# A change to a kernel

A Trainium2 kernel in raw Bass. Each change is traced through the code before it is run; then its result is given, and at the end why.

## The inputs

From the reference program:

~~~python
D_MODEL = 1024
BATCH = 1
SEQ = 256
DEPTH = 1
N_META = 16
BLOCK = 128
PAD_FRONT = BLOCK - N_META
N_HEADS = 8
QK_NOPE = 64
QK_ROPE = 32
V_DIM = 64
Q_LORA = 256
KV_LORA = 128
ROPE_THETA = 10000.0
ATTN_SCALE = (QK_NOPE + QK_ROPE) ** -0.5
ATTN_WIDTH = N_HEADS * V_DIM
CONV_DIM = 512
CONV_GROUPS = 8
CONV_W = 3
MIX_WIDTH = ATTN_WIDTH + CONV_DIM
IN_COLS = Q_LORA + KV_LORA + QK_ROPE + 3 * CONV_DIM
SPLITS = [Q_LORA, Q_LORA + KV_LORA, Q_LORA + KV_LORA + QK_ROPE,
          Q_LORA + KV_LORA + QK_ROPE + CONV_DIM, Q_LORA + KV_LORA + QK_ROPE + 2 * CONV_DIM]
N_GROUPS = 4
EXPERTS_PER_GROUP = 8
N_EXPERTS = N_GROUPS * EXPERTS_PER_GROUP
TOP_K = 2
D_FF = 256
EPS = 1e-6
NEG_INF = -1e30
POOL_WIDTH = 512
POOL_WINDOWS = (2, 4, 8, 16)
N_POOL_GROUPS = len(POOL_WINDOWS)
POOL_GROUP = POOL_WIDTH // N_POOL_GROUPS
N_Q_HEADS = 8
N_KV_HEADS = 2
HEAD_DIM = 64
Q_GROUP = N_Q_HEADS // N_KV_HEADS
Q_WIDTH = N_Q_HEADS * HEAD_DIM
KV_WIDTH = N_KV_HEADS * HEAD_DIM
def setup_inputs(seed=0):
    out = dict(first_inputs(seed))
    for name, value in second_inputs(seed + 1).items():
        if name != "x":
            out[name + "_2"] = value
    return out
def setup_inputs(seed=0):
    import zlib
    import numpy as np
    out = dict(_drawn_inputs(seed))
    spreads = {}
    factors = {'b_group_router': 4.423,
     'b_expert_router': 2.716,
     'norm_mix_2': 3.51,
     'pool_scale_2': 4.219,
     'sink_2': 64.0,
     'norm_ffn_2': 8.0}
    for name, (base, spread) in spreads.items():
        noise = np.random.default_rng([zlib.crc32(name.encode()), seed]).standard_normal(out[name].shape)
        drawn = base * np.exp(spread * noise) if base else spread * noise
        out[name] = __import__('jax').numpy.asarray(drawn.astype(out[name].dtype))
    for name, factor in factors.items():
        out[name] = (out[name] * factor).astype(out[name].dtype)
    return out
~~~

## The kernel

This version passes the check below. Parts that the changes do not touch are left out, as marked.

~~~python
from contextlib import ExitStack
import concourse.bass as bass
from concourse import mybir
F32 = mybir.dt.float32
F32R = mybir.dt.float32r
I32 = mybir.dt.int32
ALU = mybir.AluOpType
ACT = mybir.ActivationFunctionType
AX = mybir.AxisListType
P = 128
D = 1024
DT = D // P
TOK = 256
NT = TOK // P
# ... lines 15 to 22 left out
ZA = QL + KVL + ROPE
CT = 512 // P
ATTN_SCALE = QKD ** -0.5
FILL = 7
GROUPS, PER_GROUP, EXPERTS, FF = 4, 8, 32, 256
CAP = 32
PAIRS = PER_GROUP // 4
ROUNDS = TOK // CAP
GU_SLOTS = DT
Q_SLOTS = GU_SLOTS + 4
LOOPED = GROUPS - 2
POOL_WINDOWS = (2, 4, 8, 16)
PAD = 8
HD = 64
FF2 = 2816
F2T = FF2 // P
SLOTS = 8
SLOT = 2048
WORK = 17408
B1 = 17
Q_SLOT = 4
SPLIT1 = 12
MOE_GROUP = PAIRS * Q_SLOTS
B2 = 21
FFN_SLOTS = 3 * F2T // 2
SH_GATE, SH_UP, SH_DOWN = B1 - 3, B1 - 2, B1 - 1
MOE_AT = B1 - 3
SHARED_GROUP = 1
SH_GATE_AT = MOE_AT
# ... lines 52 to 58 stand in the diff
AGAIN_AT = ASIDE_END + SLOTS
AGAIN_END = AGAIN_AT + AGAIN
ASIDE_FROM = WORK - ASIDE_WORK * SLOT
STREAM = B1 + GROUPS * MOE_GROUP + B2 + FFN_SLOTS
C_ID = 0
C_FREQ = C_ID + P
# ... lines 65 to 76 left out
V_GMIX = 0
V_GQ = V_GMIX + DT
# ... lines 79 to 81 left out
V_GCONV = V_GATT + CT
V_GFFN = V_GCONV + CT
V_GMIX2 = V_GFFN + DT
V_GFFN2 = V_GMIX2 + DT
V_PSC = V_GFFN2 + DT
# ... lines 87 to 97 left out
def two_blocks(nc, x, meta, consts, small, gains, positions, stream, out):
    ctx = ExitStack()
    with ctx:
# ... lines 101 to 104 left out
        ring = sb("ring", [P, SLOTS, SLOT])
        ring_r = nc.alloc_sbuf_tensor_at("ring_r", [P, SLOTS, SLOT], F32R, offset=nc.sbuf_base - 4 * SLOTS * SLOT)
        h = sb("h", [P, NT, D])
        cst = sb("cst", [P, CN])
        vec = sb("vec", [P, VN])
        gain = sb("gain", [P, D])
        stat = sb("stat", [P, 160])
# ... lines 112 to 124 stand in the diff
        yl = single[:, 3 * SLOT + D:4 * SLOT]
        HIGHS = 4
        w_hi = [single[:, b * SLOT:(b + 1) * SLOT] for b in range(HIGHS)]
        work_at = -(-nc.sbuf_base // 512) * 512
        work = nc.alloc_sbuf_tensor_at("work", [P, WORK], F32, offset=work_at)
        work_r = nc.alloc_sbuf_tensor_at("work_r", [P, WORK], F32R, offset=work_at)
# ... lines 131 to 141 left out
        ps = ctx.enter_context(nc.psum_tensor("ps", [P, 8, 512], F32))
# ... lines 143 to 151 left out
        xn = cut(NT + 1, D)
# ... lines 153 to 203 left out
        assert top[0] >= ASIDE_FROM + SLOT
# ... lines 205 to 226 left out
        ssb, msb, rsb = scol(2), scol(2), scol(2)
# ... lines 228 to 237 left out
        rs_sq, conv_scale = scol(3), scol(4)
        x_in, x1_in, out_st = sem("x_in"), sem("x1_in"), sem("out_st")
        const_in, const2_in, gain_in = sem("const_in"), sem("const2_in"), sem("gain_in")
        full = [sem(f"slot_full{i}") for i in range(SLOTS)]
        full2 = [sem(f"slot2_full{i}") for i in range(SLOTS)]
        used, split_used = sem("slots_used"), sem("split_used")
# ... lines 244 to 250 stand in the diff
            yp_ps yp_sb s2_ps nm2_done e2_done p2_done pt2_ps pt2_sb o2_ps o2_sb sig_done br_ps br_sb
            mg_done h3_ps h3_done f_ps fsg_done fh_sum fh_high fh_done facc_ps whi_done wlo_done o2_low yp_low mg_sum mg_high att_low cm_ps cm_sb sqs_done h4_done hg_done y_done""".split()
        s = {n: sem(n) for n in names}
        def is_aside(n):
            return ASIDE_AT <= n < ASIDE_END or AGAIN_AT <= n < AGAIN_END
        def aside_number(n):
            return n - ASIDE_AT - 1 if n < ASIDE_END else n - AGAIN_AT
        def ring_number(n):
            return n if n < ASIDE_AT else n - ASIDE if n < AGAIN_AT else n - ASIDE - AGAIN
        def ring_entry(r):
            return r if r < ASIDE_AT else r + ASIDE if r + ASIDE < AGAIN_AT else r + ASIDE + AGAIN
        def home(n):
            if not is_aside(n):
                return ring[:, ring_number(n) % SLOTS, :]
# ... lines 265 to 270 stand in the diff
            return work[:, at:at + SLOT]
# ... lines 272 to 277 stand in the diff
                eng.wait_ge(full[ring_number(n) % SLOTS], 16 * (ring_number(n) // SLOTS + 1))
        def count2(n):
            return 16 * (n // SLOTS + 2 + (1 if n % SLOTS < AGAIN else 0))
        def split_slot(k):
            if k < SPLIT1:
                n = k if k < Q_SLOT else k + 2
                return n % SLOTS, full[n % SLOTS], 16 * (n // SLOTS + 1)
            n = k - SPLIT1
            return place2(n), full2[n % SLOTS], count2(n)
        def split_columns(k, half):
            return slice(half * D, 4 * ZA if k < 2 and half else (half + 1) * D)
# ... lines 289 to 291 left out
        def split_high_half(act, k, half):
# ... lines 293 to 298 left out
            act.activation(w_hi[k % HIGHS][:, a], ring[:, place, a], ACT.Copy).then_inc(s["whi_done"], 1)
        def split_low_half(dve, k, half):
# ... lines 301 to 303 left out
            dve.tensor_tensor(ring_r[:, place, a], ring[:, place, a], w_hi[k % HIGHS][:, a].bitcast(F32), ALU.subtract
# ... lines 305 to 310 left out
        def entry_at(n):
            if n < MOE_AT or n > SH_DOWN_AT:
                return n
            shared = {SH_GATE_AT: SH_GATE, SH_UP_AT: SH_UP, SH_DOWN_AT: SH_DOWN}
            return shared[n] if n in shared else n + 3 - sum(at < n for at in shared)
        def place2(n):
            return ring_number(B1 + GROUPS * MOE_GROUP + n) % SLOTS
# ... lines 318 to 327 left out
        def gather_bank(t):
            return 4 + t // 2
        def attention_out(act, hp):
            act.wait_ge(s["o_ps"], 4 * (hp + 1))
            act.activation(mrg_hi[:, hp, :], ps[:, 6 + hp % 2, 0:TOK], ACT.Copy, scale=vec[:, V_GATT + hp:V_GATT + hp + 1])
            act.activation(sq[:, hp, :], ps[:, 6 + hp % 2, 0:TOK], ACT.Square).then_inc(s["sq_done"], 1)
        def attention_low(dve, hp):
            dve.wait_ge(s["sq_done"], CT + hp + 1)
            dve.scalar_tensor_tensor(mrg_lo[:, hp, :], ps[:, 6 + hp % 2, 0:TOK], vec[:, V_GATT + hp:V_GATT + hp + 1],
                                     mrg_hi[:, hp, :].bitcast(F32), ALU.mult, ALU.subtract).then_inc(s["att_low"], 1)
        def attention2_out(act, hp):
            act.wait_ge(s["o2_ps"], 4 * (hp + 1))
            act.activation(at_hi[:, hp, :], ps[:, 6 + hp % 2, 0:TOK], ACT.Copy).then_inc(s["o2_sb"], 1)
        def attention2_low(dve, hp):
            dve.wait_ge(s["o2_sb"], hp + 1)
            dve.tensor_tensor(at_lo[:, hp, :], ps[:, 6 + hp % 2, 0:TOK], at_hi[:, hp, :].bitcast(F32), ALU.subtract
# ... lines 344 to 364 left out
        def _(sp):
            sp.dma_start(cst[:, 0:C_FIRST], consts[:, 0:C_FIRST]).then_inc(const_in, 16)
            sp.dma_start(h[:, 0, :], x[0:P, :]).then_inc(x_in, 16)
            sp.dma_start(h[:, 1, :], x[P:TOK, :]).then_inc(x1_in, 16)
            sp.dma_start(vec[:, 0:V_RB], small[:, 0:V_RB]).then_inc(const_in, 16)
            for n in range(2):
# ... lines 371 to 377 stand in the diff
                    if n >= AGAIN_AT:
                        sp.wait_ge(used, aside[1] + n - AGAIN_AT + 1)
                    if n == aside[1]:
                        sp.wait_ge(s["o_ps"], 2 * HEADS)
                        sp.wait_ge(s["convg_done"], CT)
                    if n == aside[6]:
# ... lines 384 to 390 stand in the diff
                    sp.wait_ge(split_used, gone + 1)
                elif Q_SLOT + 2 <= gone < SPLIT1 + 2:
                    sp.wait_ge(split_used, gone - 2 + 1)
                elif gone >= 0:
                    sp.wait_ge(used, gone + 1)
                sp.dma_start(home(n), stream[entry_at(n)]).then_inc(full[ring_number(n) % SLOTS], 16)
            sp.wait_ge(s["rounds_done"], 1)
            rounds = sp.value_load(rounds_i[0:1, 0:1], min_val=1, max_val=ROUNDS)
# ... lines 399 to 405 stand in the diff
            sp.dma_start(gain[:], gains[:, 1, :]).then_inc(gain_in, 16)
            for n in range(B2 + FFN_SLOTS):
                if n < SLOTS:
                    sp.wait_ge(used, rounds * (GROUPS * MOE_GROUP) + (B1 + n - SLOTS + 1))
                else:
                    sp.wait_ge(split_used, SPLIT1 + n - SLOTS + 1)
                sp.dma_start(ring[:, place2(n), :], stream[B1 + GROUPS * MOE_GROUP + n]
                             ).then_inc(full2[n % SLOTS], 16)
            for i in range(NT):
                for n in range(2):
                    sp.wait_ge(s["y_done"], n + 1 if i == 0 else 2 * NT)
                    sp.dma_start(out[i * P:(i + 1) * P, n * 512:(n + 1) * 512], xn2[:, i, n * 512:(n + 1) * 512]
                                 ).then_inc(out_st, 16)
            sp.wait_ge(out_st, 16 * 2 * NT)
        @block.scalar
        def _(act):
            act.dma_start(meta_raw, meta).then_inc(x_in, 16)
            act.dma_start(pos_i[:], positions).then_inc(const_in, 16)
            act.wait_ge(s["init"], 1)
            act.activation(conv_scale[:, 0:1], conv_scale[:, 0:1], ACT.Copy)
            act.wait_ge(const_in, 48)
            for t in range(DT):
                act.wait_ge(s["turn_ps"], t + 1)
                act.activation(x_hi[:, t, :], ps[:, t, 0:COLS], ACT.Copy,
                               scale=vec[:, V_GMIX + t:V_GMIX + t + 1]).then_inc(s["turn_act"], 1)
# ... lines 431 to 433 left out
            act.wait_ge(x_in, 32)
            act.activation(xn[0:META, 0, :], meta_raw, ACT.Square, accum_out=ssx[0:META, 0:1])
            act.activation(xn[:, 1, :], h[:, 0, :], ACT.Square, accum_out=ssx[:, 1:2])
            act.wait_ge(x1_in, 16)
# ... lines 438 to 441 left out
            for i, m, _ in TILES:
                act.wait_ge(s["z_ps"], i + 1)
                rs = rsx[0:m, i:i + 1]
                act.activation(xn[0:m, i, 0:KVL], ps[0:m, i, QL:QL + KVL], ACT.Square, scale=rs, accum_out=ssz[0:m, i:i + 1])
                if i:
                    act.activation(xn[0:m, i, KVL:KVL + QL], ps[0:m, i, 0:QL], ACT.Square, scale=rs,
                                   accum_out=ssz[0:m, 2 + i:3 + i])
                q0 = 0 if i else QL
                act.activation(zt[0:m, i, q0:ZA], ps[0:m, i, q0:ZA], ACT.Copy, scale=rs).then_inc(s["z_sb"], 1)
            act.wait_ge(s["z_ps"], 4)
            act.activation(rs_row, ps[:, 6, 0:COLS], ACT.Copy).then_inc(s["z_sb"], 1)
# ... lines 453 to 457 left out
            def conv_gate(m):
# ... lines 459 to 461 left out
                act.activation(gct[:, m % 2, 0:TOK + 2], ps[:, conv_bank(m, 0), 0:TOK + 2], ACT.Copy).then_inc(s["gc_sb"], 1)
# ... lines 463 to 469 left out
            for f in range(QL // P):
                act.activation(cqT[:, f, :], ps[:, 1, f * TOK:(f + 1) * TOK], ACT.Copy,
                               scale=vec[:, V_GQ + f:V_GQ + f + 1]).then_inc(s["c_sb"], 1)
            act.wait_ge(s["t3_ps"], 2)
            act.activation(ckvT, ps[:, 2, 0:COLS], ACT.Copy, scale=vec[:, V_GKV:V_GKV + 1]).then_inc(s["c_sb"], 1)
            act.wait_ge(s["t3_ps"], 3)
            act.activation(kT[NOPE:QKD, :, :], ps[NOPE:QKD, 0, 0:COLS].unsqueeze(1).to_broadcast([ROPE, HEADS, COLS]),
                           ACT.Copy).then_inc(s["kr_sb"], 1)
# ... lines 478 to 480 left out
            for i in range(NT):
                act.wait_ge(s["q_ps"], i + 1)
                act.activation(qtok[:, i, :], two_banks(4 + 2 * i)[:, 0:HEADS * QKD], ACT.Copy).then_inc(s["q_sb"], 1)
# ... lines 484 to 489 left out
            for hp in range(0, HEADS // 2, 2):
                act.wait_ge(s["qt_ps"], hp + 1)
                act.activation(qT[0:QKD, 2 * hp:2 * hp + 2, :], ps[0:QKD, qt_bank(hp), :].rearrange("p (a b) -> p a b", b=TOK),
                               ACT.Copy).then_inc(s["qt_act"], 1)
            split_high(act, 7)
            def beside(u):
# ... lines 496 to 506 left out
                if u == 7:
                    act.wait_ge(s["conv_ps"], 3 * CT)
                    conv_square(3)
                    for m in range(CT):
                        act.activation(mrg_hi[:, CT + m, :], mrg[:, m, :], ACT.Copy,
                                       scale=vec[:, V_GCONV + m:V_GCONV + m + 1]).then_inc(s["mrg_high"], 1)
# ... lines 513 to 519 left out
            for u in range(2 * HEADS + 1):
                if u < 2 * HEADS:
                    nk = META + P if u % 2 == 0 else COLS
                    act.wait_ge(s["nm_done"], u + 1)
                    act.activation(pm1[:, u % 3, 0:nk], pm1[:, u % 3, 0:nk], ACT.Exp, bias=nmx[:, u:u + 1], scale=-1.0,
                                   accum_out=psum_[:, u:u + 1]).then_inc(s["e_done"], 1)
                if u:
# ... lines 527 to 531 left out
                    act.activation(pt1[:, w % 2, 0:full_k], ps[:, 3 + w % 2, 0:full_k], ACT.Copy)
                    act.activation(pt1[0:META, w % 2, full_k:full_k + P], ps[0:META, 3 + w % 2, full_k:full_k + P],
                                   ACT.Copy).then_inc(s["pt_sb"], 1)
                    if FILL <= w < FILL + 4 * NT and (w - FILL) % 2:
                        j = (w - FILL) // 2
                        act.wait_ge(s["cm_ps"], j + 1)
                        act.activation(cmix[:, j, :], ps[:, share_bank(j), :], ACT.Copy).then_inc(s["cm_sb"], 1)
                beside(u)
            attention_out(act, CT - 1)
            for i in range(NT):
                act.wait_ge(s["mix_done"], 2 * i + 2)
                act.activation(two_banks(2 * i), mix[:, i, :], ACT.Square, accum_out=ssa[:, i:i + 1]).then_inc(s["ss_done"], 1)
            for i in range(NT):
                act.wait_ge(s["h1_done"], 2 * i + 2)
                act.activation(two_banks(2 * i), h[:, i, :], ACT.Square, accum_out=ssb[:, i:i + 1]).then_inc(s["ss_done"], 1)
                if i == 0:
                    act.wait_ge(s["turn_ps"], 8 + 2)
                    for t in range(DT // 2):
                        act.activation(tT[:, t, 0:P], ps[:, 4, t * P:(t + 1) * P], ACT.Copy,
# ... lines 551 to 557 stand in the diff
            act.activation(route[:, 12, 0:NT], route[:, 12, 0:NT], ACT.Exp).then_inc(s["route_d"], 1)
            def shared_silu():
                act.wait_ge(s["sgu_ps"], NT)
                for i in range(NT):
                    act.activation(sg_s[:, i, :], ps[:, 3, i * FF:(i + 1) * FF], ACT.Silu, scale=rsb[:, i:i + 1]
                                   ).then_inc(s["ssg_done"], 1)
            def column_half(n):
# ... lines 565 to 570 left out
            def moe_group(it, first=False, ending=False):
                for t in (0, 1, 4, 5):
                    act.wait_ge(s["xg_ps"], it * (DT // 2) + (t // 2 + 1))
                    act.activation(xg[:, t, :], ps[:, gather_bank(t), (t % 2) * TOK:(t % 2 + 1) * TOK], ACT.Copy,
                                   scale=vec[:, V_GFFN + t:V_GFFN + t + 1]).then_inc(s["xg_act"], 1)
                if first:
                    act.wait_ge(s["rounds_done"], 1)
                    shared_silu()
                for p in range(PAIRS):
# ... lines 580 to 582 left out
                    act.activation(hid, ps[:, 5, 0:FF].rearrange("p (a b) -> p a b", b=P), ACT.Copy
                                   ).then_inc(s["hid_done"], 1)
                    for n in range(2):
                        act.wait_ge(s["y_ps"], it * (2 * PAIRS) + (2 * p + n + 1))
                        act.activation(yh[:, n * 512:(n + 1) * 512], ps[:, 6 + n, :], ACT.Copy,
                                       scale=wsl[:, p:p + 1]).then_inc(s["yh_done"], 1)
            for g in range(LOOPED):
# ... lines 590 to 593 left out
            with act.Fori(LOOPED, final) as it:
# ... lines 595 to 606 left out
            for t in range(DT):
                act.wait_ge(s["turn_ps"], 16 + t + 1)
                act.activation(u_hi[:, t, :], ps[:, t, 0:TOK], ACT.Copy,
                               scale=vec[:, V_GMIX2 + t:V_GMIX2 + t + 1]).then_inc(s["turn_act"], 1)
# ... lines 611 to 615 left out
            act.activation(row2, ps[:, 7, 0:TOK], ACT.Copy).then_inc(s["z2_sb"], 1)
# ... lines 617 to 621 left out
            for c in range(2):
                rows = slice((1 - c) * HD, (2 - c) * HD)
                last = act.activation(k2T[rows, c + 1, :], ps[rows, 1, 0:TOK], ACT.Copy)
            last.then_inc(s["k2_sb"], 1)
            def values_out():
                act.wait_ge(s["v2_ps"], 1)
                for i in range(NT):
                    for j in (0, 2):
                        last = act.activation(v2[:, i, :].rearrange("p (a j b) -> p a j b", j=3, b=HD)[:, :, j, :],
                                              ps[:, 6, i * P:(i + 1) * P].rearrange("p (a b) -> p a b", b=HD), ACT.Copy,
                                              scale=rsd[:, i:i + 1])
                last.then_inc(s["v2_sb"], 1)
            for u in range(2 * HEADS + 1):
# ... lines 635 to 641 left out
                if u:
                    w = u - 1
                    act.wait_ge(s["pt2_ps"], w + 1)
                    act.activation(pt2[:, w % 2, :], ps[:, 4 + w % 2, 0:TOK], ACT.Copy).then_inc(s["pt2_sb"], 1)
# ... lines 646 to 653 left out
            for m in range(4):
                act.wait_ge(s["yp_ps"], m + 1)
                act.activation(yp_hi[:, m, :], ps[:, (4, 5, 0, 1)[m], 0:TOK], ACT.Copy,
                               scale=vec[:, V_PSC + m:V_PSC + m + 1]).then_inc(s["yp_sb"], 1)
# ... lines 658 to 660 left out
            for m in range(DT):
# ... lines 662 to 664 left out
                act.activation(mg_hi[:, m, :], gate[:, m, 0:TOK], ACT.Copy).then_inc(s["mg_high"], 1)
# ... lines 666 to 673 left out
            for t in range(DT):
                act.wait_ge(s["turn_ps"], 24 + t + 1)
                act.activation(u_hi[:, t, :], ps[:, turned_bank(t), 0:TOK], ACT.Copy,
                               scale=vec[:, V_GFFN2 + t:V_GFFN2 + t + 1]).then_inc(s["turn_act"], 1)
# ... lines 678 to 683 left out
            for m in range(F2T):
# ... lines 685 to 687 left out
                if m == 0:
                    act.wait_ge(s["z2_ps"], 6)
                    act.activation(row2, ps[:, 3, 0:TOK], ACT.Copy).then_inc(s["z2_sb"], 1)
# ... lines 691 to 695 left out
                act.activation(fh_hi[:, m % 4, :], fh[:, m % 4, :], ACT.Copy).then_inc(s["fh_high"], 1)
# ... lines 697 to 701 left out
            def result(i, n):
# ... lines 703 to 705 left out
                act.activation(xn2[:, i, a], xn2[:, i, a], ACT.Copy, scale=rsf[:, i:i + 1]).then_inc(s["y_done"], 1)
# ... lines 707 to 713 left out
        def _(pool):
# ... lines 715 to 759 left out
            power(msm, rsm).then_inc(s["rsm_done"], 1)
# ... lines 761 to 764 left out
            pool.wait_ge(used, AGAIN_END)
            for a in (zp, win, k2T, v2):
                pool.memset(a, 0.0).then_inc(s["zpad_done"], 1)
            def half_mean(count, ss, ms):
                pool.wait_ge(s["ss_done"], count)
                pool.tensor_scalar(ms, ss, 1.0 / D, EPS, ALU.mult, ALU.add).then_inc(s["pool_step"], 1)
                steps[0] += 1
            def rstd_halves(count, ss, ms, ms2, rs):
                pool.wait_ge(s["ss_done"], count)
                pool.wait_ge(s["pool_step"], steps[0])
                pool.tensor_scalar(ms2, ss, 1.0 / D, ms, ALU.mult, ALU.add).then_inc(s["pool_step"], 1)
# ... lines 776 to 786 left out
            for c, w in enumerate(POOL_WINDOWS):
# ... lines 788 to 802 left out
                pool.tensor_tensor(dp[:, c, :], dp[:, c, :], zp[:, c, PAD:PAD + TOK], ALU.subtract).then_inc(s["dp_done"], 1)
# ... lines 804 to 812 left out
        def _(dve):
# ... lines 814 to 824 left out
            for t in range(DT):
                dve.wait_ge(s["turn_act"], t + 1)
                dve.scalar_tensor_tensor(x_lo[:, t, :], ps[:, t, 0:COLS], vec[:, V_GMIX + t:V_GMIX + t + 1],
                                         x_hi[:, t, :].bitcast(F32), ALU.mult, ALU.subtract).then_inc(s["turn_dve"], 1)
# ... lines 829 to 966 left out
            dve.wait_ge(s["rsm_done"], 1)
# ... lines 968 to 970 left out
            def mixed(i):
                for n in range(2):
                    j = 2 * i + n
                    dve.wait_ge(s["mix_ps"], j + 1)
                    dve.wait_ge(s["cms_done"], j + 1)
                    dve.scalar_tensor_tensor(mix[:, i, n * 512:(n + 1) * 512], ps[:, j, :], rsm[:, 2 * i:2 * i + 1],
                                             cmix[:, j, :], ALU.mult, ALU.add).then_inc(s["mix_done"], 1)
            def with_gain(i):
                dve.wait_ge(s["mix_done"], 2 * i + 2)
                dve.tensor_tensor(gmix[:, i, :], mix[:, i, :], gain[:], ALU.mult).then_inc(s["gmix_done"], 1)
            def added(i):
                dve.wait_ge(s["rs_done"], 1 + i + 1)
                dve.wait_ge(s["gmix_done"], i + 1)
                for n in range(2):
                    a = slice(n * 512, (n + 1) * 512)
                    dve.scalar_tensor_tensor(h[:, i, a], gmix[:, i, a], rsa[:, i:i + 1], h[:, i, a], ALU.mult, ALU.add
                                             ).then_inc(s["h1_done"], 1)
# ... lines 988 to 1014 left out
            for i in range(NT):
                dve.wait_ge(s["lg_ps"], i + 1)
                dve.wait_ge(s["rs_done"], 3 + i + 1)
                last = dve.scalar_tensor_tensor(logit[:, i, :], ps[:, i, 0:W], rsb[:, i:i + 1], vec[:, V_RB:V_RB + W],
# ... lines 1019 to 1022 left out
            dve.tensor_tensor(rt_(1, GROUPS), gl, wide(gmax, GROUPS), ALU.subtract).then_inc(s["route_a"], 1)
            link(dve.tensor_scalar(rt_(7, GROUPS), group, BIG, -BIG, ALU.mult, ALU.add))
            em = rt_(8, EXPERTS)
            link(dve.tensor_tensor(em.rearrange("p a (b c) -> p a b c", c=PER_GROUP),
                                   el.rearrange("p a (b c) -> p a b c", c=PER_GROUP),
                                   rt_(7, GROUPS).unsqueeze(3).to_broadcast([P, NT, GROUPS, PER_GROUP]), ALU.add))
            m1, h1 = first_max(em, 13, EXPERTS)
            link(dve.scalar_tensor_tensor(rt_(9, EXPERTS), h1, -2 * BIG, em, ALU.mult, ALU.add))
# ... lines 1031 to 1043 stand in the diff
            def weights_and_rounds():
                dve.wait_ge(s["route_b"], 1)
                link(dve.tensor_reduce(rt_(0, 1), rt_(1, GROUPS), AX.X, ALU.add))
                dve.wait_ge(s["route_d"], 1)
                link(dve.tensor_scalar(rt_(10, 1), rt_(12, 1), 1.0, None, ALU.add))
                link(dve.tensor_tensor(rt_(10, 1), rt_(10, 1), rt_(0, 1), ALU.mult))
                link(dve.reciprocal(rt_(10, 1), rt_(10, 1)))
# ... lines 1051 to 1059 left out
                link(dve.tensor_scalar(cnt[:, 5:6], cnt[:, 4:5], float(GROUPS), -1.0, ALU.mult, ALU.add))
                dve.tensor_copy(rounds_i[:], cnt[:, 4:6]).then_inc(s["rounds_done"], 1)
            def select(ranks):
                for i in range(NT):
                    last = dve.tensor_tensor(
                        halves(sel[:, i, :], CAP), ranks[:, i, :].unsqueeze(2).to_broadcast([P, PER_GROUP, CAP]),
                        cst[:, C_IOTA:C_IOTA + CAP].unsqueeze(1).to_broadcast([P, PER_GROUP, CAP]), ALU.is_equal)
# ... lines 1067 to 1073 stand in the diff
                    dve.wait_ge(s["sgu_ps"], 2 * NT)
                    dve.scalar_tensor_tensor(hs_tok[:, i, :], ps[:, 5, i * FF:(i + 1) * FF], rsb[:, i:i + 1], sg_s[:, i, :],
                                             ALU.mult, ALU.mult).then_inc(s["hs_done"], 1)
            def shared_rows():
                dve.wait_ge(s["hst_ps"], 1)
                dve.tensor_copy(hs, halves(ps[:, 5, :], TOK)).then_inc(s["hst_sb"], 1)
# ... lines 1080 to 1085 left out
            def moe_group(it, ranks=None, ahead=None, first=False, shared=False, ending=False):
                for t in (2, 6):
                    dve.wait_ge(s["xg_ps"], it * (DT // 2) + (t // 2 + 1))
                    dve.tensor_tensor(xg[:, t:t + 2, :], halves(ps[:, gather_bank(t), :], TOK),
                                      vec[:, V_GFFN + t:V_GFFN + t + 2].unsqueeze(2).to_broadcast([P, 2, TOK]),
                                      ALU.mult).then_inc(s["xg_dve"], 1)
                if first:
                    weights_and_rounds()
                dve.wait_ge(s["st_ps"], it * 2 + 1)
                dve.tensor_copy(selT[:, 0:PAIRS, :], halves(ps[:, 6, :], TOK)).then_inc(s["st_sb"], 1)
# ... lines 1096 to 1099 left out
                for p in range(PAIRS):
# ... lines 1101 to 1111 left out
                    for n in range(2):
                        dve.wait_ge(s["yh_done"], it * (2 * PAIRS) + (2 * p + n + 1))
                        dve.scalar_tensor_tensor(yl[:, n * 512:(n + 1) * 512], ps[:, 6 + n, :], wsl[:, p:p + 1],
                                                 yh[:, n * 512:(n + 1) * 512].bitcast(F32), ALU.mult, ALU.subtract
# ... lines 1116 to 1141 left out
            for t in range(DT):
                dve.wait_ge(s["turn_act"], 12 + t + 1)
                dve.scalar_tensor_tensor(u_lo[:, t, :], ps[:, t, 0:TOK], vec[:, V_GMIX2 + t:V_GMIX2 + t + 1],
                                         u_hi[:, t, :].bitcast(F32), ALU.mult, ALU.subtract).then_inc(s["turn_dve"], 1)
# ... lines 1146 to 1168 left out
            for c in range(2):
                rows = slice(c * HD, (c + 1) * HD)
# ... lines 1171 to 1197 left out
            for m in range(4):
                dve.wait_ge(s["yp_sb"], m + 1)
                dve.scalar_tensor_tensor(yp_lo[:, m, :], ps[:, (4, 5, 0, 1)[m], 0:TOK], vec[:, V_PSC + m:V_PSC + m + 1],
                                         yp_hi[:, m, :].bitcast(F32), ALU.mult, ALU.subtract).then_inc(s["yp_low"], 1)
# ... lines 1202 to 1220 left out
            for t in range(DT):
                dve.wait_ge(s["turn_act"], 20 + t + 1)
                dve.scalar_tensor_tensor(u_lo[:, t, :], ps[:, turned_bank(t), 0:TOK], vec[:, V_GFFN2 + t:V_GFFN2 + t + 1],
                                         u_hi[:, t, :].bitcast(F32), ALU.mult, ALU.subtract).then_inc(s["turn_dve"], 1)
# ... lines 1225 to 1263 left out
        def _(pe):
            def mm(o, lhsT, rhs, start, stop, **kw):
                return pe.matmul(o, lhsT, rhs, start=start, stop=stop, **kw)
# ... lines 1267 to 1270 left out
            def triple(o, stat_hl, mov_hl, first, last_k):
                (ah, al), (bh, bl) = stat_hl, mov_hl
                begin = mm(o, ah, bh, first, False, skip_group_check=True)
                mm(o, ah, bl, False, False, skip_group_check=True)
                return begin, mm(o, al, bh, False, last_k, skip_group_check=True)
            def chunk(o, k, half, acts, frees=0, turned_from=None, bank=0):
                split_ready(k, half)
                for t in range(DT):
# ... lines 1279 to 1281 left out
                    begin, last = triple(o, [w[:, c:c + P] for w in split_pair(k)], [a[:, t] for a in acts],
                                         t == 0, t == DT - 1)
                    if t == 0 and frees:
                        begin.then_inc(split_used, frees)
                return last
            def idle_products(o, lhsT, rhs, n):
                for _ in range(n):
                    mm(o, lhsT, rhs, True, True)
# ... lines 1290 to 1292 left out
            pe.wait_ge(x_in, 32)
# ... lines 1294 to 1297 left out
            pe.wait_ge(x1_in, 16)
# ... lines 1299 to 1311 left out
            for t in range(2):
                for i, m, c in TILES:
                    q0 = 0 if i else QL
                    mm(ps[0:m, i, q0:ZA], x_hi[:, t, c:c + m], split_pair(0)[1][:, t * ZA + q0:(t + 1) * ZA], False, False,
                       skip_group_check=True)
            for t in range(2, DT):
                split_ready(t // 4, (t % 4) * ZA // D if t % 4 < 2 else 1)
                pe.wait_ge(s["turn_dve"], t + 1)
                for i, m, c in TILES:
                    q0 = 0 if i else QL
                    w = [a[:, (t % 4) * ZA + q0:(t % 4 + 1) * ZA] for a in split_pair(t // 4)]
                    begin, last = triple(ps[0:m, i, q0:ZA], [x[:, t, c:c + m] for x in (x_hi, x_lo)], w, False, t == DT - 1)
                    if t == 4 and i == 0:
                        begin.then_inc(split_used, 1)
# ... lines 1326 to 1382 left out
            for hp in range(HEADS // 2):
                for j in range(2):
                    for i in range(NT):
                        last = turn(ps[0:QKD, qt_bank(hp), j * TOK + i * P:j * TOK + (i + 1) * P],
                                    qtok[:, i, (2 * hp + j) * QKD:(2 * hp + j + 1) * QKD])
                        if hp == j == i == 0:
                            last.then_inc(used, Q_SLOT + 2)
# ... lines 1390 to 1424 left out
            def conv_share(j, m):
# ... lines 1426 to 1431 left out
                begin, last = triple(ps[:, share_bank(j), :], [x[:, CT + m, i * P:(i + 1) * P] for x in (mrg_hi, mrg_lo)],
# ... lines 1433 to 1458 left out
            def mix_share(m, pieces):
                split_ready(10 + m // 2, m % 2)
                pe.wait_ge(s["att_low"], m + 1)
                for j in pieces:
                    i, n = j // 2, j % 2
                    c = (m % 2) * D + n * 512
                    begin, last = triple(ps[:, j, :], [x[:, m, i * P:(i + 1) * P] for x in (mrg_hi, mrg_lo)],
                                         [w[:, c:c + 512] for w in split_pair(10 + m // 2)], m == 0, m == CT - 1)
                    if m == CT - 1:
                        last.then_inc(s["mix_ps"], 1)
# ... lines 1469 to 1481 left out
            for i in range(NT):
                idle_products(ps[:, 7, :], w_hi[2][:, 0:P], w_hi[2][:, 0:512], 6 if i == 0 else 5)
                for t in range(DT):
                    if t % 4 == 0:
                        pe.wait_ge(s["h1_done"], 2 * i + t // 4 + 1)
# ... lines 1487 to 1492 left out
            for i in range(NT):
                for t in range(DT):
# ... lines 1495 to 1500 left out
                    if i == t == 0:
                        last.then_inc(used, B1 - 3 - Q_SLOT - 2)
                last.then_inc(s["lg_ps"], 1)
            def shared_gate(i, some):
                for t in some:
                    last = mm(ps[:, 3, i * FF:(i + 1) * FF], tT[:, t, i * P:(i + 1) * P],
                              home(SH_GATE_AT)[:, t * FF:(t + 1) * FF], i == t == 0, t == DT - 1, skip_group_check=True)
# ... lines 1508 to 1519 left out
            def shared_up():
                slot_ready(pe, SH_UP_AT)
                for i in range(NT):
                    for t in range(DT):
                        last = mm(ps[:, 5, i * FF:(i + 1) * FF], tT[:, t, i * P:(i + 1) * P],
                                  home(SH_UP_AT)[:, t * FF:(t + 1) * FF], i == t == 0, t == DT - 1, skip_group_check=True)
                        if i == t == 0:
                            last.then_inc(used, 1)
                    last.then_inc(s["sgu_ps"], 1)
            def shared_turned():
# ... lines 1530 to 1533 left out
                last.then_inc(s["hst_ps"], 1)
            def shared_down():
                slot_ready(pe, SH_DOWN_AT)
                pe.wait_ge(s["hst_sb"], 1)
                for i in range(NT):
                    for n in range(2):
                        for f in range(2):
                            last = mm(ps[:, 2 * i + n, :], hs[:, f, i * P:(i + 1) * P],
                                      home(SH_DOWN_AT)[:, f * D + n * 512:f * D + (n + 1) * 512], False, False,
                                      skip_group_check=True)
                            if i == n == f == 0:
                                last.then_inc(used, 1)
# ... lines 1546 to 1570 stand in the diff
                def places():
                    if first:
                        pe.wait_ge(s["rounds_done"], 1)
                    for p in range(PAIRS):
                        for i in range(NT):
                            last = turn(ps[:, 6, p * TOK + i * P:p * TOK + (i + 1) * P],
                                        sel[:, i, p * P:(p + 1) * P].bitcast(F32))
                    last.then_inc(s["st_ps"], 1)
                    for p in range(PAIRS):
                        for i in range(NT):
                            last = mm(ps[:, 7, 4 * p:4 * p + 4], sel[:, i, p * P:(p + 1) * P].bitcast(F32),
                                      comb[:, i, bass.ds(g * PER_GROUP + 4 * p, 4)], i == 0, i == NT - 1)
                    last.then_inc(s["st_ps"], 1)
                def gathered(t):
                    if t in (0, 1, 4, 5):
                        pe.wait_ge(s["xg_act"], it * 4 + (t + 1 if t < 2 else t - 1))
                    elif t in (2, 6):
# ... lines 1588 to 1665 left out
            def moe_slot(it):
                def ready(k):
                    n = B1 - ASIDE - AGAIN + k
                    pe.wait_ge(full[n % SLOTS], it * (16 * MOE_GROUP // SLOTS) + 16 * (n // SLOTS + 1))
# ... lines 1670 to 1713 left out
            def values(i):
                for t in range(DT):
                    begin, last = triple(ps[:, 6, i * P:(i + 1) * P], [u[:, t, i * P:(i + 1) * P] for u in (u_hi, u_lo)],
# ... lines 1717 to 1780 left out
            for m in range(DT):
# ... lines 1782 to 1785 left out
                for b, src in ((0, (yp_hi, yp_lo)), (1, (at_hi, at_lo))):
                    for k in range(4):
                        c = (m % 2) * D + (4 * b + k) * P
                        begin, last = triple(ps[:, 2 + m % 4, b * TOK:(b + 1) * TOK],
                                             [w[:, c:c + P] for w in split_pair(SPLIT1 + n)], [x[:, k, :] for x in src],
                                             k == 0, k == 3)
                        if m % 2 == b == k == 0:
                            begin.then_inc(split_used, 1)
                last.then_inc(s["br_ps"], 1)
            for k in range(DT):
# ... lines 1796 to 1798 left out
                for q in range(2 * NT):
                    i, nn = q // 2, q % 2
                    c = (k % 2) * D + nn * 512
                    begin, last = triple(ps[:, (0, 1, 6, 7)[q], :], [x[:, k, i * P:(i + 1) * P] for x in (mg_hi, mg_lo)],
                                         [w[:, c:c + 512] for w in split_pair(SPLIT1 + n)], k == 0, k == DT - 1)
                    if k % 2 == 0 and q == 0:
                        begin.then_inc(split_used, 1)
# ... lines 1806 to 1815 left out
            def ffn_gate_up(m):
# ... lines 1817 to 1820 left out
                for b in range(2):
# ... lines 1822 to 1828 left out
                    for t in range(DT):
# ... lines 1830 to 1834 left out
                        begin = mm(o, ah[:, c:c + P], both, t == 0, False, skip_group_check=True)
                        if m and b == t == 0:
                            begin.then_inc(split_used, 1)
                        last = mm(o[:, TOK:2 * TOK], al[:, c:c + P], u_hi[:, t, :], False, t == DT - 1, skip_group_check=True)
                last.then_inc(s["f_ps"], 1)
            def ffn_down(i2):
# ... lines 1841 to 1847 left out
                for k, (m, q) in enumerate(steps):
# ... lines 1849 to 1852 left out
                    begin, last = triple(ps[:, q, :], [x[:, m % 4, i * P:(i + 1) * P] for x in (fh_hi, fh_lo)],
                                         [w[:, c:c + 512] for w in split_pair(SPLIT1 + n)], m == 0, m == F2T - 1)
                    if k == 0:
                        begin.then_inc(split_used, 1)
# ... lines 1857 to 1909 left out
def weight_stream(inputs):
# ... lines 1911 to 1929 left out
    chunks = [cols(wi, base + m * P) for m in range(CT) for base in (gc, xi, gb)]
# ... lines 1931 to 1992 left out
~~~

## The check

Each version is built for the chip and then run in the instruction-level simulator with its race detector on. The run must end, and the outputs must be finite and agree with the reference within bounds. A version can fail by a data race, a semaphore race, a deadlock, NaN or inf, wrong values, a read of memory that it has not written, or a refusal by the build. The simulator fills memory that was never written with NaN and refuses most reads of bytes that still belong to an earlier tile. The race detector takes semaphore waits and drains, with what follows from them, as order. Queue order serves between TensorE's matmuls and transposes, except in the row-tile case below; on another engine it does not order a compute instruction's write after an earlier compute instruction's read, whatever the distance. It also counts as data races, when nothing orders them, two engines on one PSUM bank and 32-partition quadrant, reads included; two matmuls from different row tiles of one tiling mode into one bank and quadrant; and two Pool instructions in which different Q7 cores both read or both write the same 16 partitions, the cores being counted from each operand's start partition. A wait on an engine's compute instruction covers its earlier compute instructions. Most reads of SBUF or PSUM bytes last written under another tensor's name are refused, padding included.

## Change 1, to the kernel above

~~~diff
--- before.py
+++ after.py
@@ -52,7 +52,7 @@
 UP_BEHIND, TURNED_BEHIND, DOWN_BEHIND = 2, 1, 4
 SH_UP_AT = MOE_AT + 1 + SHARED_GROUP * MOE_GROUP + UP_BEHIND + 1
 SH_DOWN_AT = SH_UP_AT + Q_SLOTS + DOWN_BEHIND - UP_BEHIND + 1
-ASIDE, ASIDE_WORK = 9, 6
+ASIDE, ASIDE_WORK = 10, 6
 ASIDE_AT = MOE_AT + SLOTS
 ASIDE_END = ASIDE_AT + ASIDE
 AGAIN = 2
@@ -112,13 +112,13 @@
         pos_i = sb("pos_i", [P, NT], I32)
         rounds_i = sb("rounds_i", [P, 2], I32)
         single = sb("single", [P, 4 * SLOT], F32R)
+        rows = nc.alloc_sbuf_tensor_at("rows", [P, 2 * SLOT], F32, offset=nc.sbuf_base - 4 * 4 * SLOT)
         yields = nc.alloc_sbuf_tensor_at("yields", [P, SLOT], F32, offset=nc.sbuf_base - 4 * SLOT)
         turned = sb("turned", [P, 2, DT * COLS], F32R)
         turned_w = nc.alloc_sbuf_tensor_at("turned_w", [P, 2 * DT * COLS], F32, offset=nc.sbuf_base - 4 * 2 * DT * COLS)
         def halved(a, n, w):
             return a[:, 0:n * w].rearrange("p (a b) -> p a b", b=w)
-        xh = halved(single, NT, D)
-        xl = halved(single[:, NT * D:2 * NT * D], NT, D)
+        xf = halved(rows, NT, D)
         sel = halved(single[:, 2 * SLOT:], NT, PER_GROUP * CAP)
         selT = halved(single[:, 5 * SLOT // 2:], PAIRS, TOK)
         yh = single[:, 3 * SLOT:3 * SLOT + D]
@@ -244,7 +244,7 @@
         names = """init ss_done rs_done xn_done turn_ps turn_act turn_dve z_ps z_sb rz_done zn_done kr_done
             conv_ps gc_sb conv_done convg_done mrg_high t3_ps c_sb kr_sb q_ps q_sb kn_ps kn_sb v_ps v_sb qr_done
             qt_ps qt_act qt_dve s_ps pad_done cu_done nm_done e_done p_done pt_ps pt_sb o_ps sq_done ssm_ps msm_done
-            rsm_done mix_ps mix_done h1_done xh_done xl_done hst_ps hst_sb lg_ps route_a route_b route_c route_d
+            rsm_done mix_ps mix_done h1_done xf_done hst_ps hst_sb lg_ps route_a route_b route_c route_d
             chosen_done rank_ps rounds_done sgu_ps ssg_done hs_done cms_done gmix_done gmoe_done dve_step pool_step sin_in tab_done
             sel_done rank_step st_ps st_sb xg_ps xg_act xg_dve gu_ps sg_done ht_done ht_ps hid_done y_ps yh_done yl_done
             moe_done h2_done z2_ps z2_sb q2_ps q2_sb k2_ps k2_sb v2_ps v2_sb g_ps g_sb zpad_done dp_done
@@ -265,6 +265,8 @@
             i = aside_number(n)
             if i < 0:
                 return yields[:]
+            if i == 8:
+                return rows[:, SLOT:2 * SLOT]
             if i in (5, 6):
                 return turned_w[:, (i - 5) * SLOT:(i - 4) * SLOT]
             at = ASIDE_FROM + (i + 1 if i < 5 else 0) * SLOT
@@ -272,6 +274,8 @@
         def slot_ready(eng, n):
             if n == ASIDE_AT:
                 eng.wait_ge(x1_in, 32)
+            elif n == ASIDE_END - 1:
+                eng.wait_ge(x_in, 48)
             elif is_aside(n):
                 eng.wait_ge(full2[aside_number(n)], 16 if n < ASIDE_END else 32)
             else:
@@ -371,7 +375,7 @@
                 sp.dma_start(ring[:, n, 0:4 * ZA], stream[n][:, 0:4 * ZA]).then_inc(full[n], 16)
             sp.dma_start(vec[:, V_RB:], small[:, V_RB:]).then_inc(const2_in, 16)
             aside = range(ASIDE_AT, ASIDE_END)
-            order = list(range(2, MOE_AT + 6)) + list(aside[1:6]) + [MOE_AT + 6, MOE_AT + 7, *aside[6:8], aside[0], aside[8]]
+            order = list(range(2, MOE_AT + 6)) + list(aside[1:6]) + [MOE_AT + 6, MOE_AT + 7, *aside[6:8], aside[0], *aside[8:]]
             order += list(range(ASIDE_END, B1 + LOOPED * MOE_GROUP))
             for n in order:
                 if is_aside(n):
@@ -384,7 +388,8 @@
                         sp.wait_ge(s["mix_ps"], 2 * NT)
                     if n == aside[8]:
                         sp.wait_ge(s["h1_done"], 2 * NT)
-                    sp.dma_start(home(n), stream[entry_at(n)]).then_inc(x1_in if n == aside[0] else full2[aside_number(n)], 16)
+                    sp.dma_start(home(n), stream[entry_at(n)]).then_inc(
+                        x1_in if n == aside[0] else x_in if n == aside[9] else full2[aside_number(n)], 16)
                     continue
                 gone = ring_entry(ring_number(n) - SLOTS)
                 if 0 <= gone < Q_SLOT:
@@ -399,7 +404,7 @@
             with sp.Fori(LOOPED, rounds * GROUPS) as it:
                 g = sp.snap(it % GROUPS)
                 for k in range(MOE_GROUP):
-                    n = B1 + MOE_GROUP + k
+                    n = B1 + LOOPED * MOE_GROUP + k
                     sp.wait_ge(used, it * MOE_GROUP + (B1 + k - SLOTS + 1))
                     sp.dma_start(home(n), stream[bass.ds(g * MOE_GROUP + B1 + k, 1)].rearrange("a p f -> p (a f)")
                                  ).then_inc(full[ring_number(n) % SLOTS], 16)
@@ -551,7 +556,7 @@
                                        scale=vec[:, V_GFFN + t:V_GFFN + t + 1]).then_inc(s["turn_act"], 1)
             for i in range(NT):
                 act.wait_ge(s["rs_done"], 3 + i + 1)
-                act.activation(xh[:, i, :], h[:, i, :], ACT.Copy, scale=rsb[:, i:i + 1]).then_inc(s["xh_done"], 1)
+                act.activation(xf[:, i, :], h[:, i, :], ACT.Copy, scale=rsb[:, i:i + 1]).then_inc(s["xf_done"], 1)
             act.wait_ge(s["route_a"], 1)
             act.activation(route[:, 1, 0:NT * GROUPS], route[:, 1, 0:NT * GROUPS], ACT.Exp).then_inc(s["route_b"], 1)
             act.wait_ge(s["route_c"], 1)
@@ -1031,13 +1036,8 @@
             m2, h2 = first_max(rt_(9, EXPERTS), 18, EXPERTS)
             dve.tensor_tensor(rt_(12, 1), m2, m1, ALU.subtract).then_inc(s["route_c"], 1)
             dve.tensor_tensor(chosen, h1, h2, ALU.add).then_inc(s["chosen_done"], 1)
-            def low_rows(i):
-                dve.wait_ge(s["xh_done"], i + 1)
-                dve.scalar_tensor_tensor(xl[:, i, :], h[:, i, :], rsb[:, i:i + 1], xh[:, i, :].bitcast(F32),
-                                         ALU.mult, ALU.subtract).then_inc(s["xl_done"], 1)
             dve.wait_ge(s["chosen_done"], 1)
             link(dve.tensor_scalar(rankp[:, :, 0:EXPERTS], chosen, -1e4, 1e4, ALU.mult, ALU.add))
-            low_rows(0)
             dve.wait_ge(s["rank_ps"], 1)
             link(dve.tensor_tensor(rankp[:, :, 0:EXPERTS], rankp[:, :, 0:EXPERTS], halves(ps[:, 2, 0:NT * EXPERTS], EXPERTS),
                                    ALU.add))
@@ -1067,7 +1067,6 @@
                 last.then_inc(s["sel_done"], 1)
                 return last
             select(rankp[:, :, 0:PER_GROUP])
-            low_rows(1)
             def shared_hidden():
                 for i in range(NT):
                     dve.wait_ge(s["ssg_done"], i + 1)
@@ -1546,25 +1545,19 @@
             def moe_group(it, g, moe_slot, freed, first=False, shared=False, ending=False):
                 def keep_warm(p):
                     if ending and p == PAIRS - 1:
-                        idle_products(ps[:, 5, :], xh[:, 0, 0:P], xh[:, 0, 0:512], 4)
+                        idle_products(ps[:, 5, :], selT[:, 0, 0:P], single[:, 5 * SLOT // 2:5 * SLOT // 2 + 512], 4)
                 def split_scatter(p):
                     return ending and p == PAIRS - 1
                 pe.wait_ge(s["sel_done"], it + 1)
                 if first:
-                    pe.wait_ge(s["xh_done"], NT)
+                    pe.wait_ge(s["xf_done"], NT)
                 def gather(chunks):
                     for t in chunks:
                         for i in range(NT):
-                            begin = mm(ps[:, gather_bank(t), (t % 2) * TOK:(t % 2 + 1) * TOK], xh[:, i, t * P:(t + 1) * P],
-                                       sel[:, i, :], t % 2 == i == 0, False, skip_group_check=True)
+                            last = mm(ps[:, gather_bank(t), (t % 2) * TOK:(t % 2 + 1) * TOK], xf[:, i, t * P:(t + 1) * P],
+                                      sel[:, i, :].bitcast(F32), t % 2 == i == 0, i == NT - 1, skip_group_check=True)
                             if first and t == i == 0:
-                                begin.then_inc(used, 1)
-                    if first and 0 in chunks:
-                        pe.wait_ge(s["xl_done"], NT)
-                    for t in chunks:
-                        for i in range(NT):
-                            last = mm(ps[:, gather_bank(t), (t % 2) * TOK:(t % 2 + 1) * TOK], xl[:, i, t * P:(t + 1) * P],
-                                      sel[:, i, :], False, i == NT - 1, skip_group_check=True)
+                                last.then_inc(used, 1)
                         if t % 2:
                             last.then_inc(s["xg_ps"], 1)
                 gather(range(4))
~~~

### Trace

1. The hunks in order:
- `ASIDE` 9 to 10: stream entry indices.
- `rows`: F32 alias over the first half of `single`; `xf` replaces `xh` and `xl`.
- Semaphore `xf_done` replaces two names.
- `home`: aside number 8 lives in `rows[:, SLOT:2 * SLOT]`.
- `slot_ready`: the last aside waits `x_in` 48.
- SP `order`: `*aside[8:]`; aside[9] increments `x_in`.
- SP loop base: `B1 + LOOPED * MOE_GROUP + k`.
- ACT writes `xf`.
- DVE loses `low_rows`.
- PE gather: one fp32 product in place of two F32R ones; the warm-up operands become `selT`.

2. Indices. MOE_AT=14, MOE_GROUP=24, ASIDE_AT=22, ASIDE_END=32, AGAIN_AT=40, AGAIN_END=42. SH_UP_AT=14+1+24+2+1=42 and SH_DOWN_AT=42+12+4-2+1=57. Entry 42 stays a ring entry, because `is_aside` stops at 41. Asides are 22..31, with aside numbers -1 to 8; number 8 would overflow the eight `full2` semaphores. Both the increment (`x_in if n == aside[9]`) and the wait (`n == ASIDE_END - 1`, tested before `is_aside`) avoid `full2[8]`. The repeat entries 40 and 41 have numbers 0 and 1 and wait 32 on `full2[0]` and `full2[1]`, the second increment of each. `count2` counts exactly those, so it still holds.

3. Ring reuse. Entry 32 has ring number 22; its predecessor is `ring_entry(14)`=14, so SP waits `used` 15. Entry 39: ring 29, predecessor 21. Entry 42: ring 30, predecessor `ring_entry(22)`=32, wait 33, and 32 was loaded earlier. Entry 64: ring 52, predecessor 44+12=56. Entries 40 and 41 wait `used` 24 and 25, after entries 23 and 24 are consumed, which are exactly the former tenants of their homes. None of these waits asks for an entry that SP has yet to load, so no cycle forms here.

4. Dynamic loop. Is the new base needed, and does it agree with PE? With the old base, k=0 gives n=41, which is now an aside. The new base gives n=65+k, ring 53+k, slot 5 at k=0. PE uses `n = B1 - ASIDE - AGAIN + k` = 5+k, slot 5. At it=2, k=0 PE waits 2*48+16=112; the DMA of ring number 53 is the seventh on slot 5, 7*16=112. At k=23 the ring number is 76, slot 4, and PE has 28: 96+64=160, which equals 16*(76//8+1)=160. The guard `it * MOE_GROUP + (B1 + k - SLOTS + 1)` gives 58 at k=0; the predecessor is ring 45, entry 57, hence 58. Since 24 is a multiple of 8 the slots repeat each trip. The counts close.

5. After the loop, `place2(0)` is (113-12)%8=5. The guard is `rounds * 96 + 10` for n=0, naming the entry eight back, also in slot 5. It matches.

6. `x_in`. Earlier increments are x (16) and meta (16), and printed waits are 32. Could the new 16 satisfy a wait for 32 early? SP issues aside[9] after `wait_ge(s["h1_done"], 2 * NT)`, and `h1_done` descends from products that follow PE's and ACT's waits of 32. The wait of 48 needs all three DMAs complete, which agrees with the Trainium skill's DMA page: only the full count means all data has landed. Left-out x_in waits, if any, are not judged.

7. Where aside[9] lands. `rows` starts at the base minus 4*4*SLOT, the start of `single`; `rows[:, 2048:4096]` are the bytes of `w_hi[1]`. The last split of block 1 there is k=9 (k=10 and 11 use 2 and 3). `mix_share` reads 10 and 11, so k=9 is consumed in the conv share, before `cms_done`. DVE's `mixed` waits `cms_done` and `mix_ps` ahead of `h1_done`, so four `h1_done` imply PE is through with `w_hi[1]`; the printed warm-ups there use `w_hi[2]`. `sel` begins at 4096 and does not overlap. Only `rows` writes and reads this range until block 2 rewrites `w_hi[1]` as `single`. The reuse guard there is left out, but the old kernel needed it to outlast `xl`, read by every group's gather; the aside is consumed in group 0.

8. `xf`. It takes `rows[:, 0:2048]`, `w_hi[0]`, as `xh` did. ACT writes it under `rows` after `rs_done`, PE reads it under `rows` after `xf_done` NT=2. Later trips only read it. Tensor name and write order agree.

9. Gather operands. `xf` is F32 and `sel` is bitcast to F32, so both types match; `places()` already uses `sel` so bitcast. Output is 256 columns per half bank. For t=0, i=0 starts and clears the bank; t=0, i=1 adds; t=1, i=0 has no start, finds its columns' bits clear and overwrites; i=1 adds. This is the rule of the Trainium skill's PSUM page. Groups are no longer interleaved, and the gather's own second start in that bank comes only in the next group. `last` at t=i=0 is the first product, so `used` gains its one increment; `xg_ps` still rises at odd t, twice per four chunks. Numerically, a full fp32 product against a 0/1 matrix replaces high plus low parts.

10. Removed DVE work. `low_rows` carried waits on `xh_done`. Does a later DVE write to `h` or `sel` lose its order? `select` still follows `rank_ps`. For ACT's read of `h`, PE waits `xf_done` before the first gather and DVE waits `xg_ps`, so any update of `h` by the experts comes later. `xl_done` is waited nowhere else on the printed lines. The removal leaves no printed gap.

11. Warm-up. `selT` begins at `single` 5120 and spans 512 columns; the right operand is the same 512 columns, F32R on both sides. DVE fills all of it before `st_sb`. The read occurs at p=1 of the ending group; the `st_sb` wait on PE is left out, but pair 0's scatter needs it too. No further group overwrites `selT`, and the bank written is 5 as before.

12. Name check. `rows = slice(...)` occurs inside the ACT and DVE bodies, so it is local there; `home` closes over the outer tensor.

13. Weighing. Index arithmetic, semaphore totals and aliases all agree. The riskiest access is the aside[9] DMA into old `w_hi[1]` bytes, closed by `sp.wait_ge(s["h1_done"], 2 * NT)` just ahead of it in SP order. The forecast is that the version passes, with the left-out PE lines as the remaining doubt.

Verdict before the run: it passes the check (chance of passing: 82 in 100).

### Result

The version passed the check. It also gave the right result on a Trainium2 chip.

## Why change 1 passed

A near version failed with a data race:

~~~text
RaceCondition: Single-core race (core 0)
WRITE(single) without proper synchronization with prior op READ(single) which is PE instruction #1314, but this WRITE is only synchronized with PE instructions through #1310.
Prior Instruction I-4862 :  PE Matmult out=[dt.float32@ps_set+2560:[[4096, 128], [1, 512]]] in=[dt.float32r@single_set+6144:[[8192, 128], [1, 512]], dt.float32r@single_set+5120:[[8192, 128], [1, 128]]] start_tensor_calc=True stop_tensor_calc=True tile_size=(128, 128) tile_position=(0, 0) 
[cut]
~~~

From that version to this one:

~~~diff
--- before.py
+++ after.py
@@ -1546,5 +1546,5 @@
                 def keep_warm(p):
                     if ending and p == PAIRS - 1:
-                        idle_products(ps[:, 5, :], selT[:, 0, 0:P], yh[:, 0:512], 4)
+                        idle_products(ps[:, 5, :], selT[:, 0, 0:P], single[:, 5 * SLOT // 2:5 * SLOT // 2 + 512], 4)
                 def split_scatter(p):
                     return ending and p == PAIRS - 1
~~~

The place most easily broken is the `ending` warm-up, which reads `single` on PE only to stay busy. This version reads `selT[:, 0, 0:P]` and `single[:, 5 * SLOT // 2:5 * SLOT // 2 + 512]`, both inside columns 5120 to 5631. The only printed writer there in a group is DVE's `selT` copy, made before any pair, and no later group copies again. Block 2's reuse through `w_hi[2]` has its guard left out.

The near version's moving operand was `yh[:, 0:512]`, columns 6144 to 6655. The message shows exactly that: output `ps_set+2560` is bank 5, inputs `single_set+6144` and `single_set+5120`. ACT rewrites `yh` for each pair after `act.wait_ge(s["y_ps"], ...)`. The message is cut before it names the write; likely it is this activation. By the message the write is ordered after PE only through #1310, while the read is #1314, consistent with the four idle products coming after the awaited one. A wait on a PE instruction covers only that instruction and earlier ones, so the read stays open.

The rule is the check's: a write after another engine's read needs a wait reaching that read. In the earlier kernel the warm-up read `xh`, which the experts' steps do not rewrite on the printed lines. The passing version also ran correctly on the chip; the near one there is not run.

The trace in hindsight. Step 11 decided it: the warm-up reads the 512 columns of `selT`, and "No further group overwrites selT". The recount agrees: 5 * 2048 / 2 = 5120, and PAIRS * TOK = 512. The trace ranked the aside[9] DMA as riskiest, while the near version failed at the warm-up.

Step 7's "k=9 is consumed in the conv share" rests on left-out lines, as do its block 2 reuse guard and step 11's `st_sb` wait on PE. The simulator pass settles these for the check, and the right result on the chip agrees.

To carry over. When a filler matmul's operand is replaced, list every writer of the new columns on other engines and check that the wait of each write that comes after the filler reaches past it, since a wait on an earlier product does not cover it.
